# A change to a kernel

A Trainium2 kernel in raw Bass. Each change is traced through the code before it is run; then its result is given, and at the end why.

## The inputs

From the reference program:

~~~python
D_MODEL = 1024
BATCH = 1
SEQ = 512
DEPTH = 1
HEAD_DIM = 64
D_MIX = D_MODEL
GDN_HEADS = (D_MIX // 2) // HEAD_DIM
GDN_WIDTH = GDN_HEADS * HEAD_DIM
SWA_Q_HEADS = (D_MIX - GDN_WIDTH) // HEAD_DIM
SWA_KV_HEADS = 2
SWA_GROUP = SWA_Q_HEADS // SWA_KV_HEADS
SWA_WIDTH = SWA_Q_HEADS * HEAD_DIM
SWA_KV_WIDTH = SWA_KV_HEADS * HEAD_DIM
WINDOW = 128
CONV_WIDTH = 4
CHUNK = 64
D_FF = ((8 * D_MODEL // 3 + 255) // 256) * 256
PROJ_WIDTH = 4 * GDN_WIDTH + 2 * GDN_HEADS + SWA_WIDTH + 2 * SWA_KV_WIDTH
EPS = 1e-6
N_META = 16
N_BRANCH = 4
POOL_WINDOWS = (2, 4, 8, 16)
POOL_GROUP = 64
POOL_W = POOL_GROUP * 4
MLA_HEADS = 8
QK_NOPE = 64
QK_ROPE = 32
V_DIM = 64
Q_RANK = 256
KV_RANK = 128
ROPE_THETA = 10000.0
MLA_W = MLA_HEADS * V_DIM
Q_BLOCK = 128
CONF_W = 256
CONF_K = 31
SC_W = 256
SC_K = 3
IN_W = sum(IN_SPLITS)
_drawn_inputs = setup_inputs
def setup_inputs(seed=0):
    out = dict(first_inputs(seed))
    for name, value in second_inputs(seed + 1).items():
        if name != "x":
            out[name + "_2"] = value
    return out
def setup_inputs(seed=0):
    import zlib
    import numpy as np
    out = dict(_drawn_inputs(seed))
    spreads = {}
    factors = {'q_norm_w': 3.929,
     'k_norm_w': 4.373,
     'gate_bias_2': 8.0,
     'pool_scale_2': 19.297,
     'q_norm_g_2': 8.0,
     'kv_norm_g_2': 8.0,
     'conf_dw_b_2': 6.435,
     'conf_ln_g_2': 23.499,
     'conf_ln_b_2': 50.204,
     'sinks': 4.001}
    for name, (base, spread) in spreads.items():
        noise = np.random.default_rng([zlib.crc32(name.encode()), seed]).standard_normal(out[name].shape)
        drawn = base * np.exp(spread * noise) if base else spread * noise
        out[name] = __import__('jax').numpy.asarray(drawn.astype(out[name].dtype))
    for name, factor in factors.items():
        out[name] = (out[name] * factor).astype(out[name].dtype)
    return out
~~~

## The kernel

This version passes the check below. Parts that the changes do not touch are left out, as marked.

~~~python
from contextlib import ExitStack
import numpy as np
import concourse.bass as bass
from concourse import mybir
F32 = mybir.dt.float32
F32R = mybir.dt.float32r
ALU = mybir.AluOpType
ACT = mybir.ActivationFunctionType
AX = mybir.AxisListType
P = 128
D = 1024
KD = D // P
T = 512
# ... lines 14 to 31 left out
CONST_W = {}
_at = 0
for _name, _w in (("ident", 128), ("ones", 128), ("onesbd", 128), ("m16", 64), ("m16T", 64), ("m32", 64),
                  ("m64", 64), ("future", 64), ("eye", 64), ("sel", 512), ("pick", 4 * 40 * 2),
                  ("two", 2), ("reset", 512), ("invw", 2), ("causal", 128), ("own", 8)):
    CONST_W[_name] = (_at, _w)
# ... lines 38 to 45 left out
def shape_constants():
    c = np.zeros((P, CONST_COLS), np.float32)
    def put(name, a):
        o, w = CONST_W[name]
# ... lines 50 to 67 left out
    pick = np.zeros((P, 2, NJ, 40))
    for j in range(NJ):
        for h in (0, 1):
            sel[2 * j + h, j, 64 * h:64 * h + 64] = 1
            sel[32 + 2 * j + h, j, 64 * h:64 * h + 64] = 1
            pick[64 * h:64 * h + 64, 0, j, 2 * j + h] = 1
            pick[64 * h:64 * h + 64, 1, j, 32 + 2 * j + h] = 1
    put("sel", sel)
    put("pick", pick)
# ... lines 77 to 99 left out
def program(nc, a, out, known):
    ctx = ExitStack()
    counted, reached = {}, {}
    with ctx:
# ... lines 104 to 108 left out
        def signal(stage, *index):
            reached[stage] = reached.get(stage, 0) + 1
            counted[(stage,) + index] = reached[stage]
            return sem(stage), 1
        def done(stage, *index):
            return sem(stage), (known[(stage,) + index] if known else 1)
        def sb(name, width, rows=P):
            return ctx.enter_context(nc.sbuf_tensor(name, [rows, width], F32))
# ... lines 117 to 139 left out
        ARENA = 19960
        with ExitStack() as over:
            arena = over.enter_context(nc.sbuf_tensor("arena", [P, ARENA], F32))
        with ExitStack() as over:
            arena_r = over.enter_context(nc.sbuf_tensor("arena_r", [P, ARENA], F32R))
        KA = FFN_PARTS[0][1]
        with ExitStack() as over:
            a_buf = over.enter_context(nc.sbuf_tensor("a_split", [P, 2 * KA * T], F32R))
        act_split = a_buf[:, :].rearrange("p (s k t) -> p s k t", s=2, k=KA)
        ctx.enter_context(nc.sbuf_tensor("ybr_place", [P, 10 * T], F32))
        m_buf = ctx.enter_context(nc.sbuf_tensor("m_split", [P, 2 * KD * T], F32R))
        mix_split = m_buf[:, :].rearrange("p (s k t) -> p s k t", s=2, k=KD)
        real = slice(META, TM)
        def h_of(tag, s, k):
            return h_split[:, s, k, real] if tag == "3" else h_even[:, s, k, :]
        def cst(name, rows=P):
            o, w = CONST_W[name]
            return consts[0:rows, o:o + w]
        ident, ones, onesbd = cst("ident"), cst("ones"), cst("onesbd")
        class Cut:
            def __init__(self, buf, at=0, end=None):
                self.buf, self.at = buf, at
                self.end = end or buf.shape[1]
            def take(self, width, rows=P, lo=0):
                r = self.buf[lo:lo + rows, self.at:self.at + width]
                self.at += width
                assert self.at <= self.end, (self.at, self.end)
                return r
        small_cut = Cut(small)
        modT, modA1, modA2, cs = small_cut.take(48), small_cut.take(8), small_cut.take(8), small_cut.take(8)
        sinks, nega, dtb = small_cut.take(8), small_cut.take(1), small_cut.take(1)
        ssum, sroot, srstd = small_cut.take(4), small_cut.take(4), small_cut.take(4)
        hmeta = small_cut.take(8 * META)
        cA_all = small_cut.take(NC * NJ).rearrange("p (n j) -> p n j", n=NC)
        cB = [small_cut.take(NC) for _ in range(NJ)]
        eglast = [small_cut.take(NC) for _ in range(NJ)]
        hss, hrs = small_cut.take(NB * GH), small_cut.take(NB * GH)
        rq = small_cut.take(NB * GH)
        smax, snmax, ssumx, sden = (small_cut.take(16) for _ in range(4))
        rqm = small_cut.take(NB)
        wqk, fss, frs = small_cut.take(1), small_cut.take(8), small_cut.take(8)
        msum = small_cut.take(2)
        epsc, eps64, eps96 = small_cut.take(1), small_cut.take(1), small_cut.take(1)
        cols = small_cut.take(128)
        warm = small_cut.take(1)
        gate_bias0 = small_cut.take(2)
        A1 = Cut(arena)
        qkv = A1.take(12 * T).rearrange("p (m t) -> p m t", m=12)
        gz = A1.take(NJ * T).rearrange("p (m t) -> p m t", m=NJ)
        sq = A1.take(4 * T).rearrange("p (m t) -> p m t", m=4)
# ... lines 190 to 197 stand in the diff
        B1 = Cut(arena, base1)
        raw = [B1.take(T + 3) for _ in range(3)]
        gate_tmp = [B1.take(T) for _ in range(4)]
        sk, sv = sacc, arena[:, base1 + 12 * T:base1 + 13 * T]
        B2 = Cut(wscratch)
        vs = B2.take(T).rearrange("p (b d) -> p b d", b=NB)
        kdup = B2.take(2 * T).rearrange("p (g t) -> p g t", g=2)
        alibi = B2.take(8 * 2 * WIN)
        SINK = 2 * WIN
        sc = B2.take(8 * (SINK + 1)).rearrange("p (h k) -> p h k", h=8)
        pr = [B2.take(2 * (SINK + 1)).rearrange("p (h k) -> p h k", h=2) for _ in range(2)]
        prT = [B2.take(4 * WIN) for _ in range(2)]
        C1 = Cut(arena, 0)
        x_in = C1.take(4 * D).rearrange("p (b f) -> p b f", b=4)
        rows1, rows2 = C1.take(P), C1.take(P)
        meta_in = C1.take(D)
        c_rows = cols[0:KD, :]
        early_ada = {(i, h): hscratch[:, (2 * n + h) * PANEL:(2 * n + h + 1) * PANEL] for n, i in enumerate((2, 0)) for h in range(2)}
        early_ada |= {half: C1.take(PANEL) for half in ((3, 0), (3, 1), (1, 0))}
        C1b = Cut(arena, base1)
        hpre = C1b.take(KD * T).rearrange("p (k t) -> p k t", k=KD)
        rbc = C1b.take(META)
        diag = C1b.take(4 * P).rearrange("p (b t) -> p b t", b=4)
        gate_acc = C1b.take(2 * P)
        early_ada[1, 1] = C1b.take(PANEL)
        h1_pre = acc_buf[:, 0:T], diag.rearrange("p b t -> p (b t)")
        row_of = lambda i: tball[0:1, 0:512] if i == 3 else row_buf[1][0:1, :]
        def ada_half(i, h):
            return early_ada[i, h].rearrange("p (k n) -> p k n", k=4) if i < 4 else W(f"ada{i}{h}")
        def ada_loaded(i, h):
            return arrived(f"ada{i}{h}") if i < 4 else loaded(f"ada{i}{h}")
        diag3 = arena[:, 10 * T:11 * T].rearrange("p (b t) -> p b t", b=4)
        hpre3 = arena[:, 0:KD * T].rearrange("p (k t) -> p k t", k=KD)
        raw3 = arena_r[:, 22 * T:22 * T + 2 * KD * TM].rearrange("p (s k t) -> p s k t", s=2, k=KD)
        factor_of = {"2": arena[:, 36 * T:37 * T]}
        def raw2(s, k):
            tile = 16 + k if s else k if k < 4 else 8 + k
            return a_buf[:, tile * T:(tile + 1) * T]
        def raw_of(tag, s, k):
            return raw2(s, k) if tag == "2" else raw3[:, s, k, real]
        def pre_of(tag, k):
            return (hpre3 if tag == "3" else hpre)[:, k, :]
        adaacc = [post[:, 0:512], post[:, 512:1024]]
        def acc_of(i):
            return adaacc[{2: 0, 0: 1, 3: 0}.get(i, i % 2)]
        G1, G2 = Cut(arena, base1), Cut(hscratch)
        by_chunk = lambda t: t.rearrange("p (n c) -> p n c", n=NC)
# ... lines 245 to 257 left out
        sel_r = arena_r[:, base1 + 13 * T:base1 + 14 * T]
        rows_r = [arena_r[:, base1 - (2 - i) * T:base1 - (1 - i) * T] for i in range(2)]
# ... lines 260 to 271 left out
        unused = CONST_W["m16"][0]
# ... lines 273 to 278 left out
        cq_split = [arena_r[:, c:c + 2 * T].rearrange("p (k t) -> p k t", k=2) for c in (at, at + 2 * TM)]
        ckvrep = arena_r[:, at + 2 * TM + 2 * T:at + 2 * TM + 2 * T + 2 * P].rearrange("p (s t) -> p s t", s=2)
        rope_all = M2.take(TM + HD)
        rope, twice = rope_all[:, 0:TM], rope_all[HD:P, TM:]
        ckv_split = arena_r[:, M2.at:M2.at + 2 * TM].rearrange("p (s t) -> p s t", s=2)
# ... lines 284 to 298 left out
        ksq_split = arena_r[:, at:at + 2 * TM].rearrange("p (s t) -> p s t", s=2)
        at += 2 * TM + 6 * T
        conf_split = arena_r[:, at:at + 4 * T].rearrange("p (s k t) -> p s k t", s=2, k=2)
        ones_r = arena_r[:, at + 4 * T:at + 4 * T + P]
# ... lines 303 to 311 left out
        y_hi, y_lo = ([arena_r[:, t * T:(t + 1) * T] for t in tiles] for tiles in (yhi_tiles, range(10)))
# ... lines 313 to 337 left out
        panel("abk", KD, 168, [(0, 32, w_cols(w_in, 2048, 32)), (32, 8, w_cols(w_in, 2056, 8)),
# ... lines 339 to 447 left out
        SPLIT_AT = (2, 5, 7, 9, 11)
# ... lines 449 to 481 left out
        def _(pe):
            mm, tr = nc.tensor.matmul, nc.tensor.transpose
            def project(key, name, c0, m, rhs, n, release=False, between={}):
                o = open_tile(pe, *key)
                pe.wait_ge(*done("w_lo", name))
                hi, lo = split_of(name)
                kn = hi.shape[1]
                for k in range(kn):
                    for i, (w, s) in enumerate(((hi, 0), (hi, 1), (lo, 0))):
                        last = mm(o[0:m, 0:n], w[:, k, c0:c0 + m], rhs(s, k), start=k + i == 0,
                                  stop=k == kn - 1 and i == 2)
                    if k == kn - 1:
                        last.then_inc(*fill(*key))
                    for work, *index in between.get(k, ()):
                        work(*index)
                if release:
                    last_tile_of[name] = key
            def norm_stats(tag):
                o = open_tile(pe, "sum" + tag)
                pe.wait_ge(*done("sqsum" + tag, KD - 2))
                for b in range(4):
# ... lines 503 to 505 left out
                    last = mm(o[:, b:b + 1], hsq[1][:, b * P:(b + 1) * P], ones[:, 0:1], start=False, stop=True)
# ... lines 507 to 545 left out
                o = open_tile(pe, "x", k)
                for b in range(4):
                    last = tr(o[:, b * P:(b + 1) * P], x_in[:, b, k * P:(k + 1) * P], ident)
                last.then_inc(*fill("x", k))
            pe.wait_ge(*copied("c"))
            ada_rows(2, 1)
            norm_spread("1", diag)
            ada(2)
            pe.wait_ge(*arrived("rows", 20))
            o = open_tile(pe, "vec")
            tr(o[:, 0:V1_N], rows1[0:V1_N, :], ident[0:V1_N, 0:V1_N])
            tr(o[:, P:P + V2_N], rows2[0:V2_N, :], ident[0:V2_N, 0:V2_N]).then_inc(*fill("vec"))
            ada_rows(0, 1)
            ada(0)
            ada_rows(3, 0)
            def meta_columns():
                pe.wait_ge(*arrived("meta"))
                o = open_tile(pe, "meta")
                for k in range(KD):
                    last = tr(o[:, k * META:(k + 1) * META], meta_in[0:META, k * P:(k + 1) * P], ident[0:META, 0:META])
                last.then_inc(*fill("meta"))
                o = open_tile(pe, "spreadmeta")
                pe.wait_ge(*done("dve_vectors", "diagmeta"))
                mm(o[:, 0:META], ones[0:META, :], rbc[0:META, 0:META], start=True, stop=True).then_inc(*fill("spreadmeta"))
            hx = lambda s, k: h_even[:, s, k, :]
            def first_tiles(name, chunk_ready, parts, order=range(KD), between={}):
                outs = [open_tile(pe, *part[0]) for part in parts]
                pe.wait_ge(*done("w_lo", name))
                hi, lo = split_of(name)
                for at, k in enumerate(order):
                    pe.wait_ge(*chunk_ready(k))
                    for o, (key, c0, n, rhs) in zip(outs, parts):
                        for i, (w, s) in enumerate(((hi, 0), (hi, 1), (lo, 0))):
                            last = mm(o[:, 0:n], w[:, k, c0:c0 + P], rhs(s, k), start=at + i == 0,
                                      stop=at == len(order) - 1 and i == 2)
                        if at == len(order) - 1:
                            last.then_inc(*fill(*key))
                    for work, *index in between.get(k, ()):
                        work(*index)
                last_tile_of[name] = parts[-1][0]
            def h_ready(tag):
                return lambda k: done("h" + tag, k)
            pick = pick_r.rearrange("p (w j c) -> p w j c", w=2, j=NJ)
            length_tile = [None]
            def head_lengths(m):
                if m == 0:
                    length_tile[0] = open_tile(pe, "hsum", hold=True)
# ... lines 593 to 599 stand in the diff
                    let_go("hsum")
            def first_panels():
                outs = [open_tile(pe, "pj", c) for c in range(2)]
                def part(i, k, c, w, s):
                    return mm(outs[2 * i + c][:, :], split_of(f"qkv{i}")[w][:, k, P * c:P * c + P], hx(s, k),
                              start=k + w + s == 0, stop=k == KD - 1 and (w, s) == (0, 1))
                def panel_half(i, half, between={}):
                    for k in range(4 * half, 4 * half + 4):
                        pe.wait_ge(*done("h1_hi", k))
                        for c in range(2):
                            for w in range(2):
                                part(i, k, c, w, 0)
                        pe.wait_ge(*done("h1", k))
                        for c in range(2):
                            last = part(i, k, c, 0, 1)
                            if k == KD - 1:
                                last.then_inc(*fill("pj", 2 * i + c))
                        if k in between:
                            ada_part(*between[k])
                pe.wait_ge(*done("w_lo", "qkv0"))
                panel_half(0, 0, {1: (3, True, True)})
                ada_part(3, False, False)
                ada_rows(1, 1)
                outs += [open_tile(pe, "pj", c) for c in range(2, 4)]
                pe.wait_ge(*done("w_hi", "qkv1"))
                for k in range(4):
                    for c in range(2):
                        for s in range(2):
                            part(1, k, c, 0, s)
                    if k == 0:
                        ada_part(1, True, True)
                ada_part(1, False, False)
                pe.wait_ge(*done("w_lo", "qkv1"))
                for k in range(4):
                    for c in range(2):
                        part(1, k, c, 1, 0)
                panel_half(0, 1)
                panel_half(1, 1)
                last_tile_of["qkv0"], last_tile_of["qkv1"] = ("pj", 1), ("pj", 3)
            for m in range(12):
                if m == 0:
                    first_panels()
# ... lines 642 to 654 stand in the diff
            mm(o[:, :], onesbd, hsq[0], start=True, stop=True).then_inc(*fill("sksum"))
            def gate_rows(j):
                if j == 0:
                    pe.wait_ge(*done("sel_r"))
                    pe.wait_ge(*done("rows_r", 0))
                for s, (r0, src) in enumerate(((0, rows_r[0]), (0, rows_r[1]), (HD, rows_r[0]))):
                    o = open_tile(pe, "rows", j, s)
                    mm(o[:, :], sel_r[r0:r0 + 40, j * P:(j + 1) * P], src[r0:r0 + 40, :], start=True, stop=True)\
                        .then_inc(*fill("rows", j, s))
            def gate_cols():
                for turned, (r0, r1, src) in enumerate(((0, 40, glog), (32, 72, grow))):
                    o = open_tile(pe, "cols", turned)
                    if turned == 0:
                        pe.wait_ge(*done("dve_vectors", "grows"))
                    for n in range(NC):
                        for h in range(2):
                            last = mm(o[h * HD:(h + 1) * HD, n * 64:n * 64 + 40], src[0:r1, n * CH:(n + 1) * CH],
                                      ident[0:r1, r0:r1], start=True, stop=True)
                    last.then_inc(*fill("cols", turned))
            query_tile = open_tile(pe, "sqsum", hold=True)
            def query_lengths(m):
                pe.wait_ge(*done("hsq", 9 + m))
                for b in range(NB):
                    c = (b * 4 + m) * 2
                    last = mm(query_tile[:, c:c + 2], hsq[(9 + m) % 2][:, b * P:(b + 1) * P], cst("two"), start=True, stop=True)
                last.then_inc(*(fill("sqsum") if m == 3 else signal("sqsum_step", m)))
            amid_sq = [{1: [(ada, 6)]}, {3: [(query_lengths, 0)]}, {3: [(query_lengths, 1)]}, {1: [(query_lengths, 2)], 4: [(ada, 7)]}]
            amid_gz = [{1: [(ada, 8)], 3: [(query_lengths, 3)], 5: [(gate_cols,)], 7: [(gate_rows, 0)]},
                       {3: [(gate_rows, 1)]}, {1: [(gate_rows, 2)], 7: [(gate_rows, 3)]}, {5: [(ada, 9)]}]
            for m in range(4):
                project(("sq", m), f"sq{m // 2}", P * (m % 2), P, hx, T, release=m % 2 == 1, between=amid_sq[m])
            for m in range(4):
                project(("gz", m), f"gz{m // 2}", P * (m % 2), P, hx, T, release=m % 2 == 1, between=amid_gz[m])
                if m == 0:
                    let_go("sqsum")
            o = open_tile(pe, "vs")
            pe.wait_ge(*copied("sv"))
            for b in range(NB):
                last = tr(o[:, b * P:(b + 1) * P], sv[:, b * P:(b + 1) * P], ident)
            last.then_inc(*fill("vs"))
            def sw_scores(u):
                b, hp = SWU[u]
                k0, wk = (0, WIN) if b == 0 else ((b - 1) * WIN, 2 * WIN)
                if u == 0:
                    pe.wait_ge(*done("kdup"))
                for p in range(2):
                    o = open_tile(pe, "ss", u, p)
                    r = slice(p * HD, (p + 1) * HD)
# ... lines 703 to 933 left out
            for m in range(4, KD):
                project(("mo", m), f"out{m // 2}", P * (m % 2), P, mix_of, T, release=m % 2 == 1)
# ... lines 936 to 941 left out
            for part, (c0, n) in enumerate(FFN_PARTS):
                for i in range(c0 // 2, (c0 + n) // 2):
                    for name, key in (("g", "fg"), ("u", "fu")):
# ... lines 945 to 948 left out
                        if i == 0:
                            first_tiles("u0", h_ready("2"), [(("fu", c), P * c, T, hx) for c in range(2)])
                            continue
                        for c in range(2):
                            project((key, 2 * i + c), f"{name}{i}", P * c, P, hx, T, release=c == 1)
# ... lines 954 to 959 left out
                for m in range(1, KD):
                    project(("fd", part, m), f"down{part}{m}", 0, P, act_of, T, release=True)
            pe.wait_ge(*done("h3meta"))
            hx = lambda s, k: h_split[:, s, k, real]
            half_of = [slice(0, TM // 2), slice(TM // 2, TM)]
            hall = [lambda s, k: h_split[:, s, k, half_of[0]], lambda s, k: h_split[:, s, k, half_of[1]]]
            def project_all(key, name, c0, m, release=False):
                for half in range(2):
                    project(key + (half,), name, c0, m, hall[half], TM // 2, release and half == 1)
            def project_real(key, name, m0=0):
                for c in range(2):
                    project((key, m0 + c), name, P * c, P, hx, T, release=c == 1)
            def project_pair(key, name):
                for m in range(2):
                    project_all((key, m), name, P * m, P, release=m == 1)
# ... lines 975 to 984 left out
                o = open_tile(pe, "py", m)
# ... lines 986 to 1007 left out
            pe.wait_ge(*done("act_vectors", "ones_r"))
            conf_stats("cmean")
            project_all(("ckv",), "ckr", 0, P)
            project(("kr", 0), "ckr", 64, P, hall[0], TM // 2)
            conf_stats("cvar")
            project(("kr", 1), "ckr", 64, P, hall[1], TM // 2, release=True)
# ... lines 1014 to 1084 left out
                    o = open_tile(pe, "mm", i)
# ... lines 1086 to 1121 left out
            def mix_quarter(x):
# ... lines 1123 to 1140 left out
                for k in (2 * q, 2 * q + 1):
                    for x, (w, s) in enumerate(((hi, 0), (hi, 1), (lo, 0))):
                        last = mm(early[0][:, :], w[:, k, P * (b % 2):P * (b % 2) + P], hx(s, k), start=k + x == 0,
# ... lines 1144 to 1171 left out
            for m in range(2, KD):
                for b in range(4):
                    project(("gl", m, b), f"gl{m}{b // 2}", P * (b % 2), P, hx, T, release=b % 2 == 1,
# ... lines 1175 to 1255 left out
        def _(pool):
# ... lines 1257 to 1298 left out
            for j in range(NJ + 1):
                window(j)
                if j < NJ:
# ... lines 1302 to 1313 left out
                    times(inv[j], chunked("eye"), gW[j], ALU.subtract).then_inc(*signal("p0", j))
# ... lines 1315 to 1330 left out
            def square_sum(tag):
                for m in range(1, KD - 1):
# ... lines 1333 to 1335 left out
                    nc.gpsimd.tensor_tensor(sacc, sacc, hsq[m % 2], ALU.add).then_inc(*signal("sqsum" + tag, m))
# ... lines 1337 to 1354 left out
        def _(act):
# ... lines 1356 to 1368 left out
            A(sroot, ssum, ACT.Sqrt, bias=epsc, scale=1.0 / D).then_inc(*signal("act_vectors", "root1"))
# ... lines 1370 to 1380 left out
            A(V1[:, :], bank("vec")[:, 0:V1_N], ACT.Copy).then_inc(*signal("act_vectors", "v1"))
            A(V2[:, :], bank("vec")[:, P:P + V2_N], ACT.Copy).then_inc(*read("vec"))
            split_hi = splitter(act, lambda hi, src: A(hi, src, ACT.Copy), None)
# ... lines 1384 to 1386 left out
                for k in range(KD + 1):
                    if k < KD:
                        act.wait_ge(*done("xn" + tag, k))
                        A(hpre[:, k, :], hpre[:, k, :], ACT.Identity, scale=scale[:, k:k + 1],
                          bias=modT[:, shift + k:shift + k + 1]).then_inc(*signal("mod" + tag, k))
                    if k:
                        act.wait_ge(*done("mod" + tag, k - 1))
                        hi_part("h" + tag, (k - 1,), h_of(tag, 0, k - 1), hpre[:, k - 1, :])
            def modulate_half(half):
                act.wait_ge(*done("modA1", half))
                act.wait_ge(*copied("ada", half))
                for k in range(4 * half, 4 * half + 4):
                    act.wait_ge(*done("xn1", k))
                    A(h_of("1", 0, k), hpre[:, k, :], ACT.Identity, scale=modA1[:, k:k + 1], bias=modT[:, k:k + 1])\
                        .then_inc(*signal("h1_hi", k))
            def factor_out(tag):
                act.wait_ge(*done("xn" + tag, KD - 1))
                A(factor_of[tag], bank("spread" + tag)[:, :], ACT.Copy).then_inc(*read("spread" + tag))
            def raw_hi(tag, k, weight):
                A(raw_of(tag, 0, k), xT[:, k, :], ACT.Copy, scale=weight).then_inc(*signal("raw" + tag + "_hi", k))
            split_hi()
            act.wait_ge(*filled("ada", 2))
            turned_row(0)
            modulate_half(0)
            turned_row(3)
            act.wait_ge(*arrived("meta"))
            act.wait_ge(*done("h1", 3))
            A(hpre[0:META, 0:2, :], meta_in[0:META, :].rearrange("p (k t) -> p k t", k=2), ACT.Square, accum_out=msum[0:META, 0:1]).then_inc(*signal("act_vectors", "mss"))
            act.wait_ge(*done("act_vectors", "mss"))
            A(msum[0:META, 0:1], msum[0:META, 0:1], ACT.Sqrt, bias=epsc[0:META, :], scale=1.0 / D)\
                .then_inc(*signal("act_vectors", "rootmeta"))
            split_hi()
            act.wait_ge(*filled("ada", 0))
            turned_row(1)
            modulate_half(1)
            def conv_in(m):
                act.wait_ge(*filled("pj", m))
                if m >= 3:
                    act.wait_ge(*done("conv", m - 3, 2))
                A(raw[m % 3][:, 3:], bank("pj", m)[:, :], ACT.Copy)
                A(qkv[:, m, :], bank("pj", m)[:, :], ACT.Copy, scale=V2[:, 36 + m:37 + m]).then_inc(*read("pj", m))
            def conv_out(m):
                act.wait_ge(*done("conv", m, 2))
                A(qkv[:, m, :], qkv[:, m, :], ACT.Silu).then_inc(*signal("silu", m))
            act.wait_ge(*done("rawpad"))
            def head_square(m):
                if m >= 2:
# ... lines 1434 to 1443 stand in the diff
                    conv_in(m)
# ... lines 1445 to 1451 stand in the diff
                if m == 3:
                    act.wait_ge(*arrived("const_rest"))
# ... lines 1454 to 1459 stand in the diff
            A(gate_tmp[3][0:40, :], bank("ab")[0:40, :], ACT.Copy).then_inc(*read("ab"))
            act.wait_ge(*filled("hsum"))
            A(row_buf[0][0:40, :], bank("hsum")[0:40, :], ACT.Sqrt, bias=epsc[0:40, :]).then_inc(*read("hsum"))
            act.wait_ge(*filled("sk"))
            A(sk, bank("sk")[:, :], ACT.Copy).then_inc(*read("sk"))
            act.wait_ge(*copied("sk"))
            A(hsq[0], sk, ACT.Square).then_inc(*signal("hsq", 8))
            split_hi()
            act.wait_ge(*filled("sv"))
            A(sv, bank("sv")[:, :], ACT.Copy).then_inc(*read("sv"))
            split_hi()
            act.wait_ge(*filled("sksum"))
            A(row_buf[1], bank("sksum")[:, :], ACT.Sqrt, bias=epsc, scale=1.0 / HD).then_inc(*read("sksum"))
            act.wait_ge(*copied("ab"))
            A(gate_tmp[0][32:40, :], gate_tmp[3][32:40, :], ACT.Exp, scale=-1.0).then_inc(*signal("act_vectors", "egb"))
            act.wait_ge(*arrived("gate", 3))
            A(nega[0:8, :], nega[0:8, :], ACT.Exp).then_inc(*signal("act_vectors", "ealog"))
            act.wait_ge(*done("dve_vectors", "nabs"))
            A(gate_tmp[2][0:8, :], gate_tmp[2][0:8, :], ACT.Exp).then_inc(*signal("act_vectors", "eabs"))
            act.wait_ge(*done("act_vectors", "eabs"))
            A(gate_tmp[2][0:8, :], gate_tmp[2][0:8, :], ACT.Ln, bias=1.0).then_inc(*signal("act_vectors", "lnabs"))
            for m in range(4):
                act.wait_ge(*filled("sq", m))
                A(sq[:, m, :], bank("sq", m)[:, :], ACT.Copy).then_inc(*read("sq", m))
                if m >= 2:
                    act.wait_ge(*done("sqsum_step", m - 2))
                act.wait_ge(*copied("sq", m))
                A(hsq[(9 + m) % 2], sq[:, m, :], ACT.Square).then_inc(*signal("hsq", 9 + m))
                if m % 2:
                    split_hi()
            colv = cols.rearrange("p (n s j) -> p n s j", n=NC, s=4)
            def decays(j):
                rows0 = by_chunk(bank("rows", j, 0)[:, :])
                if j == 0:
                    act.wait_ge(*copied("cols", 1))
                    A(cA_all, colv[:, :, 0, :], ACT.Exp).then_inc(*signal("cAexp"))
                act.wait_ge(*filled("rows", j, 0))
                act.wait_ge(*done("cBarg", j))
                A(gA[j], rows0, ACT.Exp).then_inc(*signal("gx", j))
                A(eglast[j], rows0[:, :, CH - 1], ACT.Exp).then_inc(*signal("eglast", j))
                A(cB[j], cB[j], ACT.Exp).then_inc(*read("rows", j, 0))
                act.wait_ge(*done("emask", j))
                A(gE[j], gE[j], ACT.Exp).then_inc(*signal("e", j))
            act.wait_ge(*filled("sqsum"))
            A(rq, bank("sqsum")[:, 0:32], ACT.Sqrt, bias=eps64).then_inc(*read("sqsum"))
            for turned in range(2):
                act.wait_ge(*filled("cols", turned))
# ... lines 1507 to 1558 left out
            for g in range(2):
                for p in range(2):
                    last = A(kdup[p * HD:(p + 1) * HD, g, :], sk[g * HD:(g + 1) * HD, :], ACT.Copy)
# ... lines 1562 to 1581 left out
            for size in (16, 32):
# ... lines 1583 to 1587 left out
                split_hi()
# ... lines 1589 to 1611 left out
            def square_of(tag, m):
# ... lines 1613 to 1616 left out
                A(hsq[m % 2] if m else sacc, xT[:, m, :], ACT.Square).then_inc(*signal("xsq" + tag, m))
            split_hi()
            for m in range(KD):
# ... lines 1620 to 1623 left out
                if m in (2, 5):
                    split_hi()
            root("2", sroot, ("sum2",), 1.0 / D, epsc)
            split_hi()
            modulate("2", modA2, 24)
            split_hi()
            factor_out("2")
            for part, (c0, n) in enumerate(FFN_PARTS):
                for i in range(c0 // 2, (c0 + n) // 2):
# ... lines 1633 to 1642 left out
                    if i:
                        split_hi()
# ... lines 1645 to 1647 left out
                    split_hi()
                for m in range(KD):
# ... lines 1650 to 1657 left out
                    split_hi()
# ... lines 1659 to 1673 left out
            split_hi()
            split_hi()
            for m in range(2):
                both(("pv", m), pv[m])
            split_hi()
# ... lines 1679 to 1681 left out
            split_hi()
# ... lines 1683 to 1685 left out
            split_hi()
# ... lines 1687 to 1689 left out
            split_hi()
            for m in range(2):
                both(("cgx", m), cgx[m])
            split_hi()
            split_hi()
# ... lines 1695 to 1697 left out
            split_hi()
# ... lines 1699 to 1707 left out
            split_hi()
            act.wait_ge(*done("yd", 1))
            A(ones_r, ones, ACT.Copy).then_inc(*signal("act_vectors", "ones_r"))
# ... lines 1711 to 1714 left out
            for m in range(2):
                act.wait_ge(*done("cmean_in", m))
                A(conf_split[:, 0, m, :], conf_sum[:, m, :], ACT.Copy).then_inc(*signal("act_vectors", "cmean_hi", m))
            mla_gate(1)
            split_hi()
# ... lines 1720 to 1726 left out
            for m in range(2):
                act.wait_ge(*done("cvar_in", m))
                A(conf_split[:, 0, m, :], conf_sq[:, m, :], ACT.Copy).then_inc(*signal("act_vectors", "cvar_hi", m))
# ... lines 1730 to 1733 left out
            A(ksq_split[:, 0, :], ksq, ACT.Copy).then_inc(*signal("act_vectors", "ksq_hi"))
            act.wait_ge(*filled("cvar"))
            A(conf_stats_[:, 1, :], bank("cvar")[:, :], ACT.Sqrt, scale=1.0 / 256, bias=epsc).then_inc(*read("cvar"))
            split_hi()
# ... lines 1738 to 1743 left out
            split_hi()
# ... lines 1745 to 1758 left out
            split_hi()
# ... lines 1760 to 1805 left out
            for u in range(len(MLU) + 2):
# ... lines 1807 to 1819 left out
                if x in (4, 8, 16, 24):
                    split_hi(0)
                if x in (5, 9, 17, 25):
                    split_hi(1)
            split_hi()
# ... lines 1825 to 1833 left out
            for m in range(2, KD):
                if m > 2:
                    split_hi()
                for b in range(4):
# ... lines 1838 to 1843 left out
                    if b % 2:
                        split_hi()
                if m == 2:
                    split_hi()
# ... lines 1848 to 1850 left out
            split_hi()
# ... lines 1852 to 1858 left out
            split_hi()
# ... lines 1860 to 1867 left out
            split_hi()
# ... lines 1869 to 1873 left out
        def _(dve):
# ... lines 1875 to 1887 left out
            split_lo = splitter(dve, None, lambda lo, src, hi: tt(lo, src, hi, ALU.subtract))
            def lo_part(stage, index, dst, src, hi):
                dve.wait_ge(*done(stage + "_hi", *index))
                tt(dst, src, hi.bitcast(F32), ALU.subtract).then_inc(*signal(stage, *index))
            def spread(tag, dg):
                dve.wait_ge(*(done("act_vectors", "root1") if tag == "1" else copied("sum" + tag)))
# ... lines 1894 to 1946 left out
            def raw_rest(tag, k, weight):
                hi = raw_of(tag, 0, k)
                dve.wait_ge(*done("raw" + tag + "_hi", k))
                stt(out=raw_of(tag, 1, k), in0=xT[:, k, :], scalar=weight, in1=hi.bitcast(F32), op0=ALU.mult, op1=ALU.subtract)\
# ... lines 1951 to 1968 left out
                        dve.wait_ge(*done("h1_pre", k - 1))
                        lo_part("h1", (k - 1,), h_of("1", 1, k - 1), h1_pre[(k - 1) % 2], h_of("1", 0, k - 1))
            def scale_half(half):
                ada_mod(2 + half)
                dve.wait_ge(*copied("ada", 2 + half))
                c = slice(4 * half, 4 * half + 4)
                stt(out=modA1[:, c], in0=modT[:, 8 + 4 * half:12 + 4 * half], scalar=1.0, in1=col("norm1", 4 * half, 4),
                    op0=ALU.add, op1=ALU.mult).then_inc(*signal("modA1", half))
            for k in range(KD):
                dve.wait_ge(*copied("x", k))
            normed("1", "xn1")
            dve.wait_ge(*done("act_vectors", "v1"))
            scale_half(0)
            split_lo()
            ada_mod(0)
            h1_rest(0)
            ada_sum(3)
            ada_sum(1)
            split_lo()
            scale_half(1)
            ada_sum(4, 0)
            ada_mod(1)
            h1_rest(1)
            dve.wait_ge(*done("act_vectors", "rootmeta"))
            link(v.reciprocal(msum[0:META, 1:2], msum[0:META, 0:1]))
            ts(rbc[0:META, 0:META], ident[0:META, 0:META], msum[0:META, 1:2], None, ALU.mult)\
                .then_inc(*signal("dve_vectors", "diagmeta"))
            hm = hmeta.rearrange("p (k t) -> p k t", k=KD)
            def meta_scaled():
                dve.wait_ge(*copied("meta"))
                dve.wait_ge(*filled("spreadmeta"))
                for k in range(KD):
                    last = stt(out=hm[:, k, :], in0=hm[:, k, :], scalar=col("pre", k), in1=bank("spreadmeta")[:, 0:META],
                               op0=ALU.mult, op1=ALU.mult)
                    last.then_inc(*(read("spreadmeta") if k == KD - 1 else signal("part")))
            dve.wait_ge(*done("h1", KD - 1))
            for i in range(2):
                v.memset(raw[i][:, 0:3], 0.0)
            v.memset(raw[2][:, 0:3], 0.0).then_inc(*signal("rawpad"))
            def conv4(m):
                dve.wait_ge(*copied("pj", m))
                tap = lambda k: V2[:, 12 * k + m:12 * k + m + 1]
                for k in range(3):
                    if k:
                        dve.wait_ge(*done("conv", m, k - 1))
                    stt(out=qkv[:, m, :], in0=raw[m % 3][:, k:k + T], scalar=tap(k), in1=qkv[:, m, :],
                        op0=ALU.mult, op1=ALU.add).then_inc(*signal("conv", m, k))
# ... lines 2016 to 2025 stand in the diff
                if m >= 4:
                    length_lo(m - 4)
                if m == 1:
                    meta_scaled()
                if m in SPLIT_AT:
                    split_lo()
                if m in (7, 11):
                    ada_mod(4 + (m - 7) // 4)
                if m in (5, 9):
                    ada_sum(5 + (m - 5) // 4)
            ada_sum(7)
            split_lo()
            dve.wait_ge(*copied("ab"))
            dve.wait_ge(*arrived("gate", 3))
            link(ts(gate_tmp[1][0:8, :], gate_tmp[3][0:8, :], dtb[0:8, :], None, ALU.add))
            stt(out=gate_tmp[2][0:8, :], in0=gate_tmp[1][0:8, :], scalar=-1.0, in1=gate_tmp[1][0:8, :], op0=ALU.mult, op1=ALU.min)\
                .then_inc(*signal("dve_vectors", "nabs"))
            dve.wait_ge(*done("gates0"))
            dve.wait_ge(*copied("hsum"))
            link(v.reciprocal(grow[0:40, :], row_buf[0][0:40, :]))
            v.memset(rows_r[0].bitcast(F32), 0.0).then_inc(*signal("rows_r0", 0))
            link(ts(grow[0:8, :], grow[0:8, :], float(HD) ** -0.5, None, ALU.mult))
            split_lo()
            ada_mod(6)
            ada_sum(8)
            dve.wait_ge(*copied("sksum"))
            link(v.reciprocal(row_buf[1], row_buf[1]))
            link(tt(wqk, col("qn"), col("kn"), ALU.mult))
            dve.wait_ge(*copied("sk"))
            stt(out=sk, in0=sk, scalar=wqk, in1=row_buf[1], op0=ALU.mult, op1=ALU.mult).then_inc(*signal("dve_vectors", "skn"))
            dve.wait_ge(*done("dve_vectors", "skn"))
            v.memset(rows_r[1].bitcast(F32), 0.0).then_inc(*signal("rows_r0", 1))
            def row_parts(i, src, hi_at, lo_at, r0):
                dve.wait_ge(*done("rows_r0", i))
                hi, lo = rows_r[i][hi_at:hi_at + 8, :], rows_r[i][lo_at:lo_at + 8, :]
                link(v.tensor_copy(hi, src[r0:r0 + 8, :]))
                return tt(lo, src[r0:r0 + 8, :], hi.bitcast(F32), ALU.subtract)
            link(row_parts(0, grow, HD, HD + 32, 0))
            dve.wait_ge(*done("act_vectors", "egb"))
            link(ts(gate_tmp[0][32:40, :], gate_tmp[0][32:40, :], 1.0, None, ALU.add))
            link(v.reciprocal(gate_tmp[0][32:40, :], gate_tmp[0][32:40, :]))
            link(v.tensor_copy(grow[64:72, :], gate_tmp[0][32:40, :]))
            link(tt(glog[32:40, :], gate_tmp[0][32:40, :], grow[32:40, :], ALU.mult))
            link(row_parts(1, glog, 32, 0, 32))
            split_lo()
            dve.wait_ge(*done("act_vectors", "lnabs"))
            dve.wait_ge(*done("act_vectors", "ealog"))
# ... lines 2073 to 2121 left out
            def decay_arg(j):
                dve.wait_ge(*filled("rows", j, 0))
                rows0 = whole("rows", j, 0)
                tt(gE[j], rows0, over_c(colv[:, :, 0, j]), ALU.subtract).then_inc(*signal("ediff", j))
                tt(cB[j], rows0[:, :, CH - 1], colv[:, :, 0, j], ALU.subtract).then_inc(*signal("cBarg", j))
# ... lines 2127 to 2190 left out
            for size in (16, 32):
# ... lines 2192 to 2195 left out
                for j in (0, 2):
                    for q in range(2):
# ... lines 2198 to 2200 left out
                        for i in range(2):
# ... lines 2202 to 2204 left out
                            tt(blocks, blocks, bank_by_pair(bank(f"c{2 * size}", j, q)[:, :])[:, i], ALU.subtract)\
# ... lines 2206 to 2208 left out
            for j in range(NJ):
# ... lines 2210 to 2212 left out
                for half in range(2):
# ... lines 2214 to 2216 left out
                    tt(gA[j][:, c, :], gA[j][:, c, :], part[:, :, 0, :], ALU.subtract).then_inc(*signal("part"))
                    tt(q_j[:, c, :], q_j[:, c, :], part[:, :, 1, :], ALU.subtract).then_inc(*read("mq", j, half))
# ... lines 2219 to 2283 left out
            for part, (c0, n) in enumerate(FFN_PARTS):
# ... lines 2285 to 2300 left out
                for m in range(KD):
                    residual(("fd", part, m), m, 40)
                    if part:
                        if m == 0:
                            dve.wait_ge(*done("meta_hi"))
                            for dst in (h_split, raw3):
                                tt(dst[:, 1, :, 0:META], hm, dst[:, 0, :, 0:META].bitcast(F32), ALU.subtract)\
# ... lines 2308 to 2334 left out
            def pooled(m, rows, src):
                return stt(out=pool_sum[m][rows, META:TM], in0=src[rows, META:TM],
                           scalar=cst("invw")[rows, m:m + 1], in1=pv[m][rows, META:TM], op0=ALU.mult, op1=ALU.subtract)
# ... lines 2338 to 2409 left out
            for m in range(2):
                dve.wait_ge(*done("act_vectors", "cmean_hi", m))
                tt(conf_split[:, 1, m, :], conf_sum[:, m, :], conf_split[:, 0, m, :].bitcast(F32), ALU.subtract)\
                    .then_inc(*signal("dve_vectors", "cmean_lo", m))
            split_lo()
            for k in range(2):
                dve.wait_ge(*done("cq_hi", k))
                stt(out=cq_split[1][:, k, :], in0=cq[:, k, :], scalar=col("q_norm", k), in1=cq_split[0][:, k, :].bitcast(F32),
                    op0=ALU.mult, op1=ALU.subtract).then_inc(*signal("cqg", k))
            dve.wait_ge(*copied("cmean"))
            for m in range(2):
                tt(conf_sum[:, m, :], conf_sum[:, m, :], conf_stats_[:, 0, :], ALU.subtract).then_inc(*signal("ccen", m))
            for m in range(2):
                dve.wait_ge(*done("act_vectors", "cvar_hi", m))
                tt(conf_split[:, 1, m, :], conf_sq[:, m, :], conf_split[:, 0, m, :].bitcast(F32), ALU.subtract)\
                    .then_inc(*signal("dve_vectors", "cvar_lo", m))
            dve.wait_ge(*done("act_vectors", "ksq_hi"))
            tt(ksq_split[:, 1, :], ksq, ksq_split[:, 0, :].bitcast(F32), ALU.subtract)\
# ... lines 2428 to 2517 left out
            for k in (0, 1, 6, 7, 8, 9, 2, 3, 4, 5):
                dve.wait_ge(*done("yhi", k))
                tt(y_lo[k], ybr[:, k, :], y_hi[k].bitcast(F32), ALU.subtract).then_inc(*signal("ylo", k))
            for m in range(2, KD):
# ... lines 2522 to 2548 left out
                if m == 2:
                    for m1 in range(2):
                        dve.wait_ge(*done("m_hi", m1))
                        stt(out=mix_split[:, 1, m1, :], in0=mix_sum_of(m1), scalar=0.5, in1=mix_split[:, 0, m1, :].bitcast(F32),
                            op0=ALU.mult, op1=ALU.subtract).then_inc(*signal("m", m1))
# ... lines 2554 to 2598 left out
~~~

## The check

Each version is built for the chip and then run in the instruction-level simulator with its race detector on. The run must end, and the outputs must be finite and agree with the reference within bounds. A version can fail by a data race, a semaphore race, a deadlock, NaN or inf, wrong values, a read of memory that it has not written, or a refusal by the build. The simulator fills memory that was never written with NaN and refuses most reads of bytes that still belong to an earlier tile. The race detector takes semaphore waits and drains, with what follows from them, as order. Queue order serves between TensorE's matmuls and transposes, except in the row-tile case below; on another engine it does not order a compute instruction's write after an earlier compute instruction's read, whatever the distance. It also counts as data races, when nothing orders them, two engines on one PSUM bank and 32-partition quadrant, reads included; two matmuls from different row tiles of one tiling mode into one bank and quadrant; and two Pool instructions in which different Q7 cores both read or both write the same 16 partitions, the cores being counted from each operand's start partition. A wait on an engine's compute instruction covers its earlier compute instructions. Most reads of SBUF or PSUM bytes last written under another tensor's name are refused, padding included.

## Change 1, to the kernel above

~~~diff
--- before.py
+++ after.py
@@ -190,8 +190,8 @@
         gates = A1.take(2 * T)
         glog, grow = gates[:, 0:T], gates[:, T:2 * T]
         hsq = [tb[i][:, 0:T] for i in range(2)]
-        hsq_split = arena_r[:, 12 * T:18 * T].rearrange("p (s b t) -> p s b t", s=2, b=3)
-        pick_r = arena_r[:, 18 * T:18 * T + CONST_W["pick"][1]]
+        hsq_split = arena_r[:, 12 * T:20 * T].rearrange("p (s b t) -> p s b t", s=2, b=4)
+        pick_r = arena_r[:, 22 * T:22 * T + CONST_W["pick"][1]]
         sacc = acc_buf[:, 0:T]
         row_buf = [A1.take(T) for _ in range(2)]
         base1 = A1.at
@@ -593,7 +593,7 @@
                     pe.wait_ge(*done("act_vectors", "pick"))
                 pe.wait_ge(*done("dve_vectors", "hsq_lo", m))
                 for s in range(2):
-                    last = mm(length_tile[0][0:40, :], pick[:, m // 4, m % 4, :], hsq_split[:, s, m % 3, :],
+                    last = mm(length_tile[0][0:40, :], pick[:, m // 4, m % 4, :], hsq_split[:, s, m % 4, :],
                               start=m + s == 0, stop=m + s == 8)
                 last.then_inc(*(fill("hsum") if m == 7 else signal("hsum_step", m)))
                 if m == 7:
@@ -642,13 +642,14 @@
                     meta_columns()
                 elif m >= 4:
                     project(("pj", m), f"qkv{m // 2}", P * (m % 2), P, hx, T, release=m % 2 == 1)
-                if m >= 5:
-                    head_lengths(m - 5)
+                if m >= 6:
+                    head_lengths(m - 6)
                 if m in (7, 11):
                     ada(4 + (m - 7) // 4)
             project(("ab",), "abk", 0, P, hx, T)
+            head_lengths(6)
+            project(("sk",), "abk", 40, P, hx, T, release=True)
             head_lengths(7)
-            project(("sk",), "abk", 40, P, hx, T, release=True)
             project(("sv",), "sv", 0, P, hx, T, release=True)
             o = open_tile(pe, "sksum")
             pe.wait_ge(*done("hsq", 8))
@@ -1434,10 +1435,10 @@
                     act.wait_ge(*done("dve_vectors", "hsq_lo", m - 2))
                 act.wait_ge(*done("silu", m))
                 A(hsq[m % 2], qkv[:, m, :], ACT.Square).then_inc(*signal("hsq", m))
-                if m >= 3:
-                    act.wait_ge(*done("hsum_step", m - 3))
+                if m >= 4:
+                    act.wait_ge(*done("hsum_step", m - 4))
                 act.wait_ge(*done("hsq", m))
-                A(hsq_split[:, 0, m % 3, :], hsq[m % 2], ACT.Copy).then_inc(*signal("act_vectors", "hsq_hi", m))
+                A(hsq_split[:, 0, m % 4, :], hsq[m % 2], ACT.Copy).then_inc(*signal("act_vectors", "hsq_hi", m))
             split_hi()
             for m in range(14):
                 if m < 12:
@@ -1445,7 +1446,7 @@
                     if m == 1:
                         act.wait_ge(*filled("meta"))
                         A(hmeta, bank("meta")[:, 0:8 * META], ACT.Copy).then_inc(*read("meta"))
-                    if m in SPLIT_AT:
+                    if m in SPLIT_AT[1:]:
                         split_hi()
                 if m >= 2:
                     conv_out(m - 2)
@@ -1454,6 +1455,8 @@
                     A(pick_r, cst("pick"), ACT.Copy).then_inc(*signal("act_vectors", "pick"))
                 if 3 <= m < 11:
                     head_square(m - 3)
+                if m == 3:
+                    split_hi()
             for r0 in (0, HD):
                 A(sel_r[r0:r0 + 40, :], cst("sel", 40), ACT.Copy).then_inc(*signal("sel_r"))
             act.wait_ge(*filled("ab"))
@@ -2016,10 +2019,10 @@
             ada_sum(4, 1)
             split_lo()
             def length_lo(m):
-                if m >= 3:
-                    dve.wait_ge(*done("hsum_step", m - 3))
+                if m >= 4:
+                    dve.wait_ge(*done("hsum_step", m - 4))
                 dve.wait_ge(*done("act_vectors", "hsq_hi", m))
-                tt(hsq_split[:, 1, m % 3, :], hsq[m % 2], hsq_split[:, 0, m % 3, :].bitcast(F32), ALU.subtract)\
+                tt(hsq_split[:, 1, m % 4, :], hsq[m % 2], hsq_split[:, 0, m % 4, :].bitcast(F32), ALU.subtract)\
                     .then_inc(*signal("dve_vectors", "hsq_lo", m))
             for m in range(12):
                 conv4(m)
~~~

### Trace

1. The diff, hunk by hunk.
 - `hsq_split` grows from three to four slots per half: `arena_r[:, 12 * T:20 * T]`. `pick_r` moves from column 18T to 22T.
 - `head_lengths` indexes `hsq_split` by `m % 4` instead of `m % 3`.
 - PE runs `head_lengths(m - 6)` from trip 6 on. `head_lengths(6)` follows "ab", and `head_lengths(7)` follows "sk".
 - ACT `head_square` waits on `hsum_step` of m-4 and indexes by `m % 4`.
 - ACT's split at trip 2 becomes a split at the end of trip 3, through `SPLIT_AT[1:]` and a new `if m == 3`.
 - DVE `length_lo` has the same m-4 wait and `m % 4` index.

2. Shapes. 20T-12T = 8T = 2 x 4 x T, so the rearrange with s=2, b=4 fits. The hi half is 12T..16T and the lo half 16T..20T. The pick width is 4*40*2 = 320 columns, below T = 512.

3. Where the bytes lie. `A1` takes qkv 0..12T, gz 12T..16T, sq 16T..20T, gates 20T..22T and `row_buf` 22T..24T, so base1 = 24T. The new `pick_r` is columns 11264..11584, inside `row_buf[0]`. `row_buf[1]`, which `row_of` uses for early ada rows, starts at 23T = 11776 and is not touched. Gates at 20T..22T touch neither new range.

4. Does an early panel still lie under the new ranges? `C1` takes 4096 for x_in, 256 for the rows and 1024 for meta_in, giving 5376. If PANEL is 4*512 = 2048, as the k=4 view and 512-wide rows suggest, (3,0), (3,1) and (1,0) end at 11520, so (1,0) covers 9472..11520 and overlaps both the new pick and slots 18T..20T. Its reader is DVE, in `ada_sum(1)`, and PE waits for that sum in `ada_part(1, False, False)`, before `panel_half(1, 1)` fills ("pj", 3). ACT writes pick in trip 3 after `conv_in(3)`, whose first line is `act.wait_ge(*filled("pj", m))`. The first `hsq_hi` and everything DVE does behind it come later still. The panel readers are finished by then.

5. Does the write to `row_buf[0]` destroy pick too early? The last reader of pick is `head_lengths(7)`, whose last matmul carries `fill("hsum")`. ACT executes `act.wait_ge(*filled("hsum"))` directly before `A(row_buf[0][0:40, :], ...)`. DVE then waits `copied("hsum")` before the reciprocal and before the memset of `rows_r[0]`, which shares 22T..23T. The memset is after the linked reciprocal. Names: rows 0:40 are written under `arena` before the `arena` read, and `rows_r[0]` is wholly written under `arena_r` before its readers. No stale name is read.

6. Does the enlarged `hsq_split` meet sq or gz? ACT writes `sq[:, 0, :]` after `filled("sq", 0)`, and PE issues that projection after `head_lengths(7)`. The wait covers PE's earlier matmuls. gz is later still. Those regions are written under `arena` before being read. Closed.

7. Slot reuse by hand. m=0..3 use slots 0..3 with no wait. m=4 reuses slot 0: ACT waits `hsum_step` 0, which PE signals after waiting `hsq_lo` 0, so both the matmul reads and DVE's read of the hi slot are past. DVE's lo write for m=4 waits for the same step. m=7 uses slot 3 and waits step 3. `hsq` itself stays a two-buffer ring under `hsq_lo` of m-2, unchanged.

8. Can the delayed PE cause a cycle? ACT does `head_square(m)` in trip m+3 and needs step m-4, which PE gives in trip m+2. For m=7: ACT trip 10 needs step 3, PE trip 9; PE needs `hsq_lo` 3, DVE trip 7; DVE needs `hsq_hi` 3, ACT trip 6. For m=4: ACT trip 7, PE trip 6, DVE trip 4, ACT trip 3. Every edge goes back. At the tail, `head_lengths(6)` needs DVE trip 10 and `head_lengths(7)` DVE trip 11; `length_lo(7)` needs step 3. Neither needs "sk".

9. The tile order: ACT reads ab, hsum, sk, while PE now fills ab, sk, hsum. Could "sk" wait for a bank that ACT frees only after reading hsum? Opening "sk" needs some bank's earlier tile read; the earlier tiles are pj, ada and ab, which ACT or DVE read before hsum. PE's "hsum" is a held tile, so the allocator is meant to step over it. `open_tile` is left out. The analogous `query_tile` stays held across several sq projections and the first gz one, so opening others beside a held tile is supported. The fill of "hsum" does not need any read of "sk".

10. Accumulation in hsum: start at m+s == 0, stop at 8 (m=7, s=1). The intervening matmuls go to other tiles. The order 0..7 is preserved, as is the count of `hsum_step` signals (m=0..6).

11. Does the moved ACT split block DVE? DVE's `split_lo` at trip 2 needs that split. It now comes after ACT's `conv_in(3)`, `conv_out(1)`, the pick copy and `head_square(0)`. `conv_in(3)` needs ("conv", 0, 2); `conv_out(1)` needs ("conv", 1, 2): DVE trips 0 and 1, before the blocked point. `head_square(0)` has no DVE wait, since m<2 and m<4. PE's pj 3 lies in `first_panels`, which uses qkv0 and qkv1, split earlier. The number of ACT splits remains five, in the same sequence.

12. One residual: this split now follows `arrived("const_rest")`. A cycle would need that transfer queued behind a load that waits on the delayed split. The DMA queue order is left out, so nothing printed shows such a cycle.

13. Operands: `pick_r` and `hsq_split` remain F32R SBUF operands. PE reads pick after `done("act_vectors", "pick")` and the slots after `hsq_lo`, which itself follows `hsq_hi`. No engine gains a PSUM operand.

14. Weighing: the riskiest new access is pick in `row_buf[0]`, closed on entry by `filled("pj", 3)` and on exit by `filled("hsum")`. The next is the later split, whose waits all point backward in the printed code. Left-out bank assignment and DMA order leave a small deadlock risk. The forecast is a pass.

Verdict before the run: it passes the check (chance of passing: 86 in 100).

### Result

The version passed the check.

## Why change 1 passed

A near version failed with a data race:

~~~text
RaceCondition: Single-core race (core 0)
WRITE(arena_r) without proper synchronization with prior op WRITE(arena) which is Pool instruction #33, but this WRITE is only synchronized with Pool instructions through #4.
Prior Instruction I-8132 :  PL Memset wait:S[bank6_filled]>=3 out=[dt.float32@arena_set+10240:[[19960, 128], [1, 1024]]] mode=Const constant=0  update:S[gates0]++1
Current Instruction I-8468 : ACT Activation wait:S[ld_const_rest]>=16 out=[dt.float32r@arena_r_set+10752:[[19960, 128], [1, 320]]] in=[dt.float32@consts_set+1280:[[2252, 128], [1, 320]], 0, 1, 0] func=ActivationFunctionType.Copy  update:S[act_vectors]++1
~~~

From that version to this one:

~~~diff
--- before.py
+++ after.py
@@ -192,5 +192,5 @@
         hsq = [tb[i][:, 0:T] for i in range(2)]
         hsq_split = arena_r[:, 12 * T:20 * T].rearrange("p (s b t) -> p s b t", s=2, b=4)
-        pick_r = arena_r[:, 21 * T:21 * T + CONST_W["pick"][1]]
+        pick_r = arena_r[:, 22 * T:22 * T + CONST_W["pick"][1]]
         sacc = acc_buf[:, 0:T]
         row_buf = [A1.take(T) for _ in range(2)]
~~~

The easiest break is where `pick_r` goes once `hsq_split` fills 12T to 20T. With T = 512, `gates = A1.take(2 * T)` covers columns 10240 to 11264.

The near version put `pick_r` at 21T, columns 10752 to 11072, inside `grow`. Its message names exactly that pair. Pool memset I-8132 writes 1024 columns from `arena` 10240. The ACT copy I-8468 writes 320 columns at `arena_r` 10752, and it is ordered only through Pool instruction 4, while the memset is 33. The rule comes from the check and the message: two engines' writes to the same bytes need a wait between them.

`pick_r = arena_r[:, 22 * T:22 * T + CONST_W["pick"][1]]` starts at 11264, the first column past the memset. It ends at 11584, inside `row_buf[0]`, so that pair no longer overlaps.

In `row_buf[0]`, ACT runs `act.wait_ge(*filled("hsum"))` before its Sqrt write. That fill rides on the last matmul that reads `pick`. Before that, `conv_in(3)` waits for the ("pj", 3) fill, which PE issues after its `ada_part` calls.

The four slots are kept by `hsum_step` of m-4, which PE signals after `hsq_lo` of m-4.

On a chip. No chip run of this version is shown, and a pass in the simulator leaves that open.

The trace in hindsight. Step 3 decided the address: gates end at 22T, so neither new range meets them. It closed by bounds the overlap that the near run hit, without knowing of the Pool memset, whose line is left out. Step 5 closed the exit with `filled("hsum")`. Steps 7 and 8 recount correctly: for m=7, step 3 comes in PE trip 9 and ACT needs it in trip 10.

Step 4 guessed PANEL = 2048. Steps 9 and 12 rested on the unseen `open_tile` and DMA order. The pass settles the deadlock doubts of steps 9, 11 and 12 for the simulator run. It does not confirm the panel size.

To carry over. When a buffer moves into a region shared by several names, compute its first and last column against every neighbour's range, early memsets by other engines included, and find the wait that separates it from the old and the next owner of those bytes.
